# A change to a kernel

A Trainium2 kernel in raw Bass. Each change is traced through the code before it is run; then its result is given, and at the end why.

## The inputs

From the reference program:

~~~python
D_MODEL = 1024
BATCH = 1
SEQ = 512
DEPTH = 1
D_MIX = 2 * D_MODEL
SSD_INNER = D_MIX // 2
SSD_HEAD_DIM = 64
SSD_HEADS = SSD_INNER // SSD_HEAD_DIM
SSD_GROUPS = 2
SSD_HEADS_PER_GROUP = SSD_HEADS // SSD_GROUPS
SSD_STATE = 128
CONV_WIDTH = 4
CONV_DIM = SSD_INNER + 2 * SSD_GROUPS * SSD_STATE
CHUNK = 128
POOL_WINDOWS = (2, 4, 8, 16)
POOL_WIDTH = D_MIX - SSD_INNER
POOL_GROUP_DIM = POOL_WIDTH // len(POOL_WINDOWS)
IN_PROJ_DIM = SSD_INNER + CONV_DIM + SSD_HEADS + POOL_WIDTH
MEM_LEN = 256
XATTN_HEADS = 4
XATTN_HEAD_DIM = D_MODEL // XATTN_HEADS
D_FF = int(math.ceil((8 * D_MODEL / 3) / 256) * 256)
EPS = 1e-6
DEPTH_2 = 2
N_A_LAYERS = DEPTH_2 // 2
N_B_LAYERS = DEPTH_2 - N_A_LAYERS
HEAD_DIM = 64
SB_HEADS = D_MODEL // HEAD_DIM
NSA_HEADS = D_MODEL // HEAD_DIM
NSA_KV_GROUPS = 4
NSA_HPG = NSA_HEADS // NSA_KV_GROUPS
CMP_LEN = 32
CMP_STRIDE = 16
CMP_HIDDEN = 256
SEL_LEN = 64
SEL_TOPK = 16
WINDOW = 512
D_FF_2 = 4 * D_MODEL
ROPE_THETA = 500000.0
def setup_inputs(seed=0):
    out = dict(first_inputs(seed))
    for name, value in second_inputs(seed + 1).items():
        if name != "x":
            out[name + "_2"] = value
    return out
def setup_inputs(seed=0):
    import zlib
    import numpy as np
    out = dict(_drawn_inputs(seed))
    spreads = {}
    factors = {'conv_b': 2.851,
     'd_skip': 6.62,
     'ssd_norm': 4.462,
     'pool_scale': 4.826,
     'xattn_norm': 8.0,
     'mem_norm': 8.0,
     'ffn_norm': 4.197,
     'kv_norm_2': 8.0,
     'cmp_pos_2': 2.78,
     'nsa_gate_b_2': 7.194,
     'final_norm_2': 2.87}
    for name, (base, spread) in spreads.items():
        noise = np.random.default_rng([zlib.crc32(name.encode()), seed]).standard_normal(out[name].shape)
        drawn = base * np.exp(spread * noise) if base else spread * noise
        out[name] = __import__('jax').numpy.asarray(drawn.astype(out[name].dtype))
    for name, factor in factors.items():
        out[name] = (out[name] * factor).astype(out[name].dtype)
    return out
~~~

## The kernel

This version passes the check below. Parts that the changes do not touch are left out, as marked.

~~~python
import concourse.bass as bass
from concourse import mybir
import numpy as np
F = mybir.dt.float32
I32 = mybir.dt.int32
R = mybir.dt.float32r
BF = mybir.dt.bfloat16
ALU = mybir.AluOpType
ACT = mybir.ActivationFunctionType
AX = mybir.AxisListType
S, D, ML = 512, 1024, 256
NEG = -1.0e30
COLS = {}
_at = 0
for _n, _w in [("mix_norm", 8), ("conv_w", 48), ("conv_b", 12), ("ssd_norm", 8), ("pool_scale", 8),
               ("xattn_norm", 8), ("mem_norm", 8), ("ffn_norm", 8), ("kv_norm", 8), ("ng", 32),
               ("first", 8), ("final", 8), ("d_skip", 8), ("cmp_pos", 32), ("dt_bias", 16), ("a_log", 16),
# ... lines 18 to 32 left out
        at, w = CONST[name]
# ... lines 34 to 46 left out
        at = CONST["CNT"][0] + 16 * n
# ... lines 48 to 51 left out
        at = CONST["NEGM"][0] + 32 * b
# ... lines 53 to 64 left out
class Lane:
    def __init__(self):
        self.last, self.ends = None, {}
    def end(self, stage):
        self.ends[stage] = self.last
class Mark:
    def __init__(self, lane, sem, by=1):
        self.lane, self.sem, self.by, self.n, self.values, self.final = lane, sem, by, 0, {}, False
    def up(self, *key):
        self.n += self.by
        self.lane.last = (self.sem, self.n)
# ... lines 76 to 88 left out
class Skipped:
    def then_inc(self, sem, by):
        return None
class Engine:
    def __init__(self, e):
        self.e, self.seen = e, {}
# ... lines 95 to 101 left out
class Tensor(Engine):
    def __init__(self, e=None):
        super().__init__(e)
        self.matmul = e.matmul if e else self.skip
        self.transpose = e.transpose if e else self.skip
class Vector(Engine):
    def __init__(self, e=None):
        super().__init__(e)
        self.tensor_tensor = e.tensor_tensor if e else self.skip
        self.tensor_scalar = e.tensor_scalar if e else self.skip
        self.scalar_tensor_tensor = e.scalar_tensor_tensor if e else self.skip
        self.tensor_copy = e.tensor_copy if e else self.skip
        self.tensor_reduce = e.tensor_reduce if e else self.skip
        self.reduce_max = e.reduce_max if e else self.skip
        self.reciprocal = e.reciprocal if e else self.skip
        self.memset = e.memset if e else self.skip
class Scalar(Engine):
    def __init__(self, e=None):
        super().__init__(e)
        self.activation = e.activation if e else self.skip
        self.copy = e.copy if e else self.skip
        self.dma_start = e.dma_start if e else self.skip
        self.preload_act_table_set = e.preload_act_table_set if e else self.skip
class Pool(Engine):
    def __init__(self, e=None):
        super().__init__(e)
        self.tensor_tensor = e.tensor_tensor if e else self.skip
        self.tensor_scalar = e.tensor_scalar if e else self.skip
class Sync(Engine):
    def __init__(self, e=None):
        super().__init__(e)
        self.dma_start = e.dma_start if e else self.skip
class Buf:
    def __init__(self, t, *freed):
        self.t, self.freed = t, list(freed)
class Ring:
    def __init__(self, bufs):
        self.bufs, self.i = bufs, 0
    def next(self):
        b = self.bufs[self.i % len(self.bufs)]
        self.i += 1
        return b
# ... lines 144 to 149 stand in the diff
    limit = nc.sbuf_usable_end
    def size(shape, dt=F):
        n = 4 if dt != BF else 2
        for x in shape[1:]:
            n *= x
        return (n + 63) // 64 * 64
    def sb(name, shape, dt=F):
        t = nc.alloc_sbuf_tensor_at(name, shape, dt, offset=base[0])
        base[0] += size(shape, dt)
        assert base[0] <= limit, (name, base[0], limit)
        return t
    class Phase:
        def __init__(self, at, tag):
            self.at, self.tag = at, tag
        def sb(self, name, shape, dt=F):
            t = nc.alloc_sbuf_tensor_at(f"{self.tag}_{name}", shape, dt, offset=self.at)
            self.at += size(shape, dt)
            assert self.at <= limit, (name, self.at, limit)
            return t
    cols = sb("cols", [128, NCOLS])
    cst = sb("cst", [128, CONST["TRI"][0]])
    maskb = sb("maskb", [128, 4, 128], BF)
    Ib = sb("Ib", [128, 128], BF)
    small = sb("small", [128, 64])
    trir = sb("trir", [128, 2, 128], R)
# ... lines 175 to 177 left out
    WH = [sb(f"wh{i}", [128, 1024], R) for i in range(NH)]
    WL = [sb(f"wl{i}", [128, 1024], R) for i in range(NH)]
    XAT = base[0]
    X = Pair(sb("XH", [128, 8, S], R), sb("XL", [128, 8, S], R))
# ... lines 182 to 189 left out
    PH0 = base[0]
    XB = Pair(*(Phase(PH0 + 4 * 8 * S * i, f"xb{i}").sb("x", [128, 8, S], R) for i in range(2)))
    XF = Pair(*(Phase(PH0 - 64 + 4 * 8 * S * i, f"xf{i}").sb("x", [128, 8, S], R) for i in range(2)))
    XN = Pair(*(Phase(XAT + 192 + 4 * 8 * S * i, f"xn{i}").sb("x", [128, 8, S], R) for i in range(2)))
# ... lines 194 to 208 left out
    x_hi, x_lo = mark(a_, "x_hi"), mark(v_, "x_lo")
# ... lines 210 to 215 left out
        at, _ = COLS[name]
        return cols[0:p, at + k:at + k + n]
    def con(name, p0=0, p1=128, a=0, b=None):
        at, w = CONST[name]
# ... lines 220 to 230 left out
    def got(ev):
        return use[ev][0]
    def fence(e, stage):
        for lane in (pe_, v_, a_, g_):
            if lane.ends.get(stage) is not None:
                e.wait_ge(*lane.ends[stage])
# ... lines 237 to 254 left out
    def unit_pair(name, ap0, ap1):
        b, a = raw(name + "b", ap1), raw(name + "a", ap0)
        before = pairs_of.get("last")
# ... lines 258 to 264 left out
        pairs_of["last"] = name
    def wcols(w, c0, n=128, r0=0, r1=None):
        v = w[r0:(r1 if r1 is not None else w.shape[0]), :].rearrange("(k p) n -> p k n", p=128)
        return v[:, :, c0:c0 + n]
# ... lines 269 to 304 left out
    def ffn_jobs(gated, groups):
# ... lines 306 to 309 left out
        last = len(groups) - 1
# ... lines 311 to 314 left out
        for g in range(1, last + 1):
# ... lines 316 to 320 left out
        return jobs + downs(last, 0, 8)
    def ffn_units(tag, gated, groups, up, gate, down):
        for kind, g, c in ffn_jobs(gated, groups):
# ... lines 324 to 329 left out
            else:
                n, c0 = groups[g], sum(groups[:g])
                if c % (8 // n) == 0:
                    unit(f"{tag}d{g}_{c // (8 // n)}", wcols(down, 128 * c, 1024 // n, 128 * c0, 128 * (c0 + n)))
# ... lines 334 to 368 left out
    SU0 = PH0 + 65728
    SU = [Phase(SU0 + 4096 * i, "su").sb(f"s{i}", [128, 8, 128]) for i in range(2)]
# ... lines 371 to 413 left out
        a, b, q0, before = pairs_of[name]
# ... lines 415 to 448 left out
    def act_hi(e, x, tag, k, src, scale=None, n=S):
        if scale is None:
            e.copy(x.hi[:, k, 0:n], src).then_inc(*x_hi.up(tag, k))
        else:
            e.activation(x.hi[:, k, 0:n], src, ACT.Copy, scale=scale).then_inc(*x_hi.up(tag, k))
    def dve_lo(e, x, tag, k, src, scale=None, n=S):
        hi, lo = x.hi[:, k, 0:n], x.lo[:, k, 0:n]
        e.wait_ge(*x_hi.at(tag, k))
        if scale is None:
            e.tensor_tensor(lo, src, hi.bitcast(F), ALU.subtract).then_inc(*x_lo.up(tag, k))
        else:
            e.scalar_tensor_tensor(lo, src, scale, hi.bitcast(F), ALU.mult, ALU.subtract).then_inc(*x_lo.up(tag, k))
# ... lines 461 to 467 left out
    acc2 = Phase(PH0 + 90304, "n2").sb("acc2", [128, S])
    norm_eps = {"n1": 1e-6, "y": 1e-6, "xa": 1e-6, "ff": 1e-6, "one": 1e-6, "st": 1e-5, "m": 1e-5, "ns": 1e-5,
# ... lines 470 to 537 left out
    xt = Phase(PH0, "p0").sb("xt", [128, 4, D])
    xv = A["x"][0].rearrange("(i p) d -> p i d", p=128)
    p0 = Phase(PH0 + 49152, "p0")
# ... lines 541 to 544 left out
        at = CONST[name][0] - CONST["TRI"][0]
# ... lines 546 to 558 left out
    def act_start(e):
# ... lines 560 to 564 left out
        for k in range(8):
            e.wait_ge(*turned.at("x", k))
            act_hi(e, X, "mix", k, got(("x", k))[:, :], col("mix_norm", k))
# ... lines 568 to 617 left out
    def dve_start(e):
# ... lines 619 to 624 left out
        for k in range(8):
            dve_lo(e, X, "mix", k, got(("x", k))[:, :], col("mix_norm", k))
# ... lines 627 to 635 left out
        e.tensor_copy(Ib[:, :], con("I"))
# ... lines 637 to 640 left out
        e.tensor_tensor(g12, col("first", 0, 8), col("ng", 0, 8), ALU.mult).then_inc(*v_made.up("const"))
        e.wait_ge(*v_made.at("const"))
    ph = Phase(PH0, "mx")
    r1 = ph.at
    dp = Pair(ph.sb("dh", [128, 8, S], R), ph.sb("dl", [128, 8, S], R))
    ph1 = Phase(r1, "my")
# ... lines 647 to 652 left out
    yp = Pair(ph.sb("yh", [128, 4, S], R), ph.sb("yl", [128, 4, S], R))
    prev = Phase(r2, "mz").sb("prev", [128, 3, D])
# ... lines 655 to 657 left out
    early = Phase(PH0 + 4 * 8 * S * 4, "mv")
    pads5 = Ring(pads.bufs + [Buf(early.sb(f"p{i}", [128, 528])) for i in range(3)])
    sums = Ring([Buf(early.sb(f"s{i}", [128, 528])) for i in range(4)])
    halves = [Buf(ph.sb(f"ps{i}", [128, 528])) for i in range(2)]
# ... lines 662 to 665 left out
    more += [Phase(r2 + 4 * 3 * D + 4 * S * i, f"mz{i}").sb("more", [128, S]) for i in range(2)]
# ... lines 667 to 724 left out
    def plan_mix():
# ... lines 726 to 754 left out
        scr = [Buf(b.t[:, 0:512], (v_made, ("conv", 7)), (g_made, ("vsum", 7)), (a_made, ("conv", 7)))
               for b in pads.bufs + halves]
# ... lines 757 to 889 left out
    def pe_mix(e):
        for n in range(NM):
# ... lines 892 to 902 left out
            if n == 25:
                t = got(("dtsum",))
                e.wait_ge(*v_made.at("acs"))
                mm(e, t[:, 64:128], con("LAST"), tcol(2), True, True).then_inc(*scored.up("last"))
# ... lines 907 to 939 left out
    def act_mix_late(e, n):
        kind, *a = JM[n]
        if kind == "v":
            k = a[0]
            e.wait_ge(*v_made.at("pooled", k))
            act_hi(e, dp, "dp", k, got(("vo", n))[:, :])
# ... lines 946 to 958 left out
    def act_mix_evict(e, n):
# ... lines 960 to 966 left out
        elif kind == "pool":
# ... lines 968 to 971 left out
            act_hi(e, yp, f"yp{k // 4}", k % 4, got(("mix", n))[:, :], col("pool_scale", k))
# ... lines 973 to 978 left out
    def act_mix(e):
        for n in range(NM):
# ... lines 981 to 1000 left out
            if n == 26:
                e.wait_ge(*scored.at("last"))
# ... lines 1003 to 1037 left out
    def act_y(e, j):
        e.wait_ge(*v_made.at("y", j))
        e.wait_ge(*proj.at("piece", NZ[7], j))
        act_hi(e, X, "y", j, xsf[:, j, :], col("ssd_norm", j))
# ... lines 1042 to 1071 left out
    def dve_mix_conv(e, n):
# ... lines 1073 to 1085 left out
        elif kind == "pool":
            k = 2 * a[0] + a[1]
            e.wait_ge(*proj.at("mix", n))
            dve_lo(e, yp, f"yp{k // 4}", k % 4, got(("mix", n))[:, :], col("pool_scale", k))
# ... lines 1090 to 1122 left out
    def dve_mix_late(e, n):
        kind, *a = JM[n]
        if kind == "v":
# ... lines 1126 to 1136 left out
            dve_lo(e, dp, "dp", k, o[:, :])
# ... lines 1138 to 1196 left out
    def dve_y(e, j):
        e.wait_ge(*v_made.at("y", j))
        dve_lo(e, X, "y", j, xsf[:, j, :], col("ssd_norm", j))
    def dve_mix(e):
# ... lines 1201 to 1207 left out
            e.tensor_tensor(sel[r, 0, :], con("I", p, p + 48, p, p + 16), con("I", p, p + 48, p + 16, p + 32),
                            ALU.add).then_inc(*v_made.up())
            e.wait_ge(*v_made.now())
            e.tensor_tensor(sel[r, 0, :], sel[r, 0, :], con("I", p, p + 48, p + 32, p + 48), ALU.add).then_inc(
                *v_made.up())
# ... lines 1213 to 1215 left out
        e.tensor_tensor(dsel[:, :], con("I", a=0, b=16), con("I", a=32, b=48), ALU.add).then_inc(*v_made.up())
        for a in (64, 96):
            e.wait_ge(*v_made.now())
            e.tensor_tensor(dsel[:, :], dsel[:, :], con("I", a=a, b=a + 16), ALU.add).then_inc(*v_made.up())
        for n in range(NM):
# ... lines 1221 to 1243 left out
            if n == 26:
                t = got(("dtsum",))
                e.wait_ge(*scored.at("last"))
# ... lines 1247 to 1286 left out
    def pool_mix(e):
        e.wait_ge(*v_made.at("pads"))
        for k in range(8):
# ... lines 1290 to 1294 left out
            for n in range(k // 2 + 1):
                d = halves[n % 2].t if n < k // 2 else take(e, ("vsum", k))
# ... lines 1297 to 1303 left out
                src, step = d, 2 * step
        e.wait_ge(*a_made.at("decay"))
        dec = tv(6)
        for c, g in NCG:
            for k in range(4 * g, 4 * g + 4):
                e.wait_ge(*v_made.at("xc", k))
            t = take(e, ("xd", c, g))
            e.tensor_tensor(t[:, :].rearrange("p (h d) -> p h d", h=8),
                            xc[:, c, 512 * g:512 * g + 512].rearrange("p (h d) -> p h d", h=8),
                            dec[:, c, 8 * g:8 * g + 8].unsqueeze(2).to_broadcast([128, 8, 64]),
                            ALU.mult).then_inc(*g_made.up("xd", c, g))
        for i in range(10):
            if i < 8:
                for h in pair_of(i):
                    et = got(("eb", h))
                    e.wait_ge(*a_made.at("ea", h))
                    e.wait_ge(*a_made.at("conv", 10 + i // 4))
                    e.tensor_tensor(et[:, :], bc[:, 2 + i // 4, :], et[:, :], ALU.mult).then_inc(*g_made.up("ce", h))
            if i >= 3:
                pool_add(e, "y", i - 3, act_squared)
        pool_add(e, "y", 7, act_squared)
        g_.end("heads")
        pool_mix_out(e)
# ... lines 1327 to 1333 stand in the diff
        plan_sum(n)
    def plan_mix_out():
        for o in range(8):
            plan(psr.next(), ("ms", o), (v_made, ("ms", o)))
            if o == 1:
                plan_spread("y")
            if o >= 1:
                plan(tmp.next(), ("mo", o - 1), (h_new, ("ms", o - 1)))
            if o == 2:
                plan(tmp.next(), ("memsq",), (a_made, ("memroot",)))
            for k in CHUNKS[o]:
                plan(psr.next(), ("memT", k), (x_lo, ("mem", k)))
        plan(tmp.next(), ("mo", 7), (h_new, ("ms", 7)))
        plan_next("xa")
    def pe_out_piece(e, o, k0, k1):
        i = UI[f"os{o}"]
        t = take(e, ("ms", o)) if k0 == 0 else got(("ms", o))
        e.wait_ge(*w_lo.at(i))
        wh, wl = shaped(WH[i % NH], i), shaped(WL[i % NH], i)
        for k in range(k0, k1):
            e.wait_ge(*x_lo.at("y", k))
            mm(e, t[:, :], wh[:, k, :], X.hi[:, k, :], k == 0, False)
# ... lines 1356 to 1380 left out
    def act_mix_out(e):
        fence(e, "heads")
        for o in range(8):
# ... lines 1384 to 1392 left out
            if o >= 1:
                e.wait_ge(*h_new.at("ms", o - 1))
                act_hi(e, XB, "xa", o - 1, H[:, o - 1, :], col("xattn_norm", o - 1))
                act_square(e, "xa", o - 1, H[:, o - 1, :])
# ... lines 1397 to 1407 left out
            for k in CHUNKS[o]:
                e.wait_ge(*turned.at("mem", k))
                act_hi(e, mp, "mem", k, got(("memT", k))[:, 0:ML], col("mem_norm", k), ML)
        e.wait_ge(*h_new.at("ms", 7))
        act_hi(e, XB, "xa", 7, H[:, 7, :], col("xattn_norm", 7))
        act_square(e, "xa", 7, H[:, 7, :])
# ... lines 1414 to 1420 left out
    def dve_out_lo(e, o):
        e.wait_ge(*h_new.at("ms", o))
        dve_lo(e, XB, "xa", o, H[:, o, :], col("xattn_norm", o))
    def dve_mix_out(e):
        fence(e, "heads")
        for o in range(8):
            if o >= 2:
                dve_out_add(e, o - 1)
            dve_weights(e, UI[f"os{o}"] + 2)
            if o == 1:
                dve_inv(e, "y")
                dve_out_add(e, 0)
            if o >= 2:
                dve_out_lo(e, o - 2)
            if o == 2:
                e.wait_ge(*a_made.at("memsq", 1, 1))
                m2 = mst[:, 0:4].rearrange("p (i j) -> p i j", j=2)
                e.tensor_tensor(mst[:, 4:6], m2[:, :, 0], m2[:, :, 1], ALU.add).then_inc(*v_made.up("memsum"))
                e.wait_ge(*a_made.at("memroot"))
                e.reciprocal(mst[:, 6:8], mst[:, 4:6]).then_inc(*v_made.up("meminv"))
            for k in CHUNKS[o]:
                dve_lo(e, mp, "mem", k, got(("memT", k))[:, 0:ML], col("mem_norm", k), ML)
        dve_out_add(e, 7)
        dve_out_lo(e, 6)
        dve_out_lo(e, 7)
        v_.end("mix")
    def pool_mix_out(e):
# ... lines 1448 to 1454 stand in the diff
    pts = Ring([Buf(Pair(php.sb(f"h{i}", [128, 2, S], R), php.sb(f"l{i}", [128, 2, S], R))) for i in range(2)])
    sm = Ring([Buf(sb_small[:, 16 * i:16 * i + 16]) for i in range(4)])
    XS = [(h, i) for h in range(4) for i in range(4)]
    def token_plan(tag, nt):
        for t in range(nt):
            plan(psr.next(), ("tok", tag, t), (a_made, ("tok", tag, t)))
    def pe_tokens(e, tag, units, x, xtag, width, nt, k2, between={}):
        banks = [take(e, ("tok", tag, t)) for t in range(nt)]
        k = 0
        for n, name in enumerate(units):
            i = UI[name]
            e.wait_ge(*w_lo.at(i))
            wh, wl = shaped(WH[i % NH], i), shaped(WL[i % NH], i)
            for kk in range(k2):
                e.wait_ge(*x_lo.at(xtag, k))
                for t in range(nt):
                    last = n == len(units) - 1 and kk == k2 - 1
                    out, ah = banks[t][:, 0:width], x.hi[:, k, 128 * t:128 * t + 128]
                    mm(e, out, ah, wh[:, kk, :], k == 0, False)
                    mm(e, out, ah, wl[:, kk, :], False, False)
                    f = mm(e, out, x.lo[:, k, 128 * t:128 * t + 128], wh[:, kk, :], False, last)
                    if last:
                        f.then_inc(*proj.up("tok", tag, t))
# ... lines 1478 to 1500 left out
    def plan_xattn():
        for o in range(8):
            plan(psr.next(), ("mk", o), (x_lo, ("kT", o)))
            if o == 3:
                plan_spread("xa")
# ... lines 1506 to 1512 left out
        for n in range(-1, 20):
# ... lines 1514 to 1530 left out
            if n == 15:
                plan(six.next(), ("xoo", 2), (h_new, ("xa", 2)))
        plan(PS[6], ("xoo", 0), (h_new, ("xa", 0)))
        plan(NB, ("xoo", 1), (h_new, ("xa", 1)))
        for o in range(3, 8):
            plan(psr.next(), ("xoo", o), (h_new, ("xa", o)))
# ... lines 1537 to 1567 left out
    def pe_xattn_scores(e, n):
# ... lines 1569 to 1571 left out
        for kk in range(2):
            o = 2 * h + kk
            qh, ql = X.hi[:, o, 128 * i:128 * i + 128], X.lo[:, o, 128 * i:128 * i + 128]
            mm(e, t[:, 0:ML], qh, KT.hi[:, o, :], kk == 0, False)
            mm(e, t[:, 0:ML], qh, KT.lo[:, o, :], False, False)
            f = mm(e, t[:, 0:ML], ql, KT.hi[:, o, :], False, kk == 1)
# ... lines 1578 to 1594 left out
    def pe_xattn(e):
        for o in range(8):
            t = take(e, ("mk", o))
            project(e, f"mk{o}", mp, "mem", t[:, 0:ML], ("mk", o), n=ML)
            if o == 1:
                pe_sum(e, "xa")
            if o == 3:
                pe_spread(e, "xa")
        for blk in range(2):
            pe_tokens(e, f"mv{blk}", [f"mv{blk}{kk}" for kk in range(4)], mp, "mem", 512, 2, 2)
        for o in range(2):
            t = take(e, ("xq", o))
            project(e, f"xq{o}", XB, "xa", t[:, :], ("xq", o))
# ... lines 1608 to 1625 left out
        pe_.end("xa")
    def act_xattn_q(e, o):
        e.wait_ge(*v_made.at("xq", o))
        act_hi(e, X, "xq", o, got(("xqs", o))[:, :])
    def act_xattn(e):
        act_weights(e, UI["mk2"])
        fence(e, "mix")
        for o in range(8):
            act_weights(e, UI[f"mk{o}"] + 2)
            if o == 2:
                act_root(e, "xa")
            if o == 4:
                act_rs(e, "xa", [(v_made, ("ms", 7))])
            if o >= 1:
                e.wait_ge(*proj.at("mk", o - 1))
                act_hi(e, KT, "kT", o - 1, got(("mk", o - 1))[:, 0:ML], n=ML)
        for blk in range(2):
            for kk in range(4):
                act_weights(e, UI[f"mv{blk}{kk}"] + 2)
                if blk == 0 and kk == 0:
                    e.wait_ge(*proj.at("mk", 7))
                    act_hi(e, KT, "kT", 7, got(("mk", 7))[:, 0:ML], n=ML)
# ... lines 1648 to 1651 left out
        for n in range(-1, 21):
# ... lines 1653 to 1659 left out
            if 0 <= n < 16:
                w, pt = got(("xm", n)), take(e, ("xp", n))
                e.wait_ge(*v_made.at("xm", n))
                e.activation(pt[:, 0:ML], got(("xs", n))[:, 0:ML], ACT.Exp, bias=w[:, 1:2], scale=1.0 / 16,
# ... lines 1664 to 1670 left out
            if n >= 8 and n % 4 == 0:
                h = (n - 8) // 4
                for m in range(2):
                    e.wait_ge(*mixed.at("xv", h, m))
                    act_hi(e, X, "xo", 2 * h + m, got(("xo", h, m))[:, :])
        for o in range(8):
            act_weights(e, UI[f"xo{o}"] + 2)
            if o >= 1:
                e.wait_ge(*h_new.at("xa", o - 1))
                if o == 1:
                    e.wait_ge(*proj.at("xq", 7))
                act_hi(e, XF, "ff", o - 1, H[:, o - 1, :], col("ffn_norm", o - 1))
                act_square(e, "ff", o - 1, H[:, o - 1, :])
                act_turned_in(e, "ff", o - 1, col("ffn_norm", o - 1))
        e.wait_ge(*h_new.at("xa", 7))
        act_hi(e, XF, "ff", 7, H[:, 7, :], col("ffn_norm", 7))
        act_square(e, "ff", 7, H[:, 7, :])
        act_turned_in(e, "ff", 7, col("ffn_norm", 7))
        a_.end("xa")
    def dve_xattn_q(e, o):
        t = take(e, ("xqs", o))
        e.wait_ge(*proj.at("xq", o))
        scaled(e, "xa", t[:, :], got(("xq", o))).then_inc(*v_made.up("xq", o))
    def dve_xattn_ql(e, o):
        e.wait_ge(*v_made.at("xq", o))
        dve_lo(e, X, "xq", o, got(("xqs", o))[:, :])
    def dve_xattn(e):
        dve_weights(e, UI["mk2"])
        fence(e, "mix")
        for o in range(8):
            dve_weights(e, UI[f"mk{o}"] + 2)
            if o == 2:
                dve_inv(e, "xa")
            if o >= 1:
                dve_lo(e, KT, "kT", o - 1, got(("mk", o - 1))[:, 0:ML], n=ML)
        for blk in range(2):
            for kk in range(4):
                dve_weights(e, UI[f"mv{blk}{kk}"] + 2)
                if blk == 0 and kk == 0:
                    dve_lo(e, KT, "kT", 7, got(("mk", 7))[:, 0:ML], n=ML)
# ... lines 1711 to 1719 left out
        for n in range(-1, 21):
            u, half = xq_of(n)
            left = 1 + (n + 1) // 2 if n % 2 and 1 <= n <= 11 else None
            if 0 <= n < 16:
                t, w = got(("xs", n)), take(e, ("xm", n))
                e.wait_ge(*scored.at("xs", n))
                e.reduce_max(w[:, 0:1], t[:, 0:ML], AX.X).then_inc(*v_made.up())
# ... lines 1727 to 1734 left out
            if 1 <= n < 17:
# ... lines 1736 to 1740 left out
                e.tensor_scalar(pt[:, 0:ML], pt[:, 0:ML], w[:, 3:4], None, ALU.mult).then_inc(*v_made.up("xp", b))
# ... lines 1742 to 1750 left out
            if n >= 8 and n % 4 == 0:
                h = (n - 8) // 4
                for m in range(2):
                    dve_lo(e, X, "xo", 2 * h + m, got(("xo", h, m))[:, :])
        def out(o):
            e.wait_ge(*proj.at("xoo", o))
            e.wait_ge(*act_squared.at("xa", o))
            add_h(e, "xa", "ms", o, got(("xoo", o))[:, :])
        def low(o):
            e.wait_ge(*h_new.at("xa", o))
            dve_lo(e, XF, "ff", o, H[:, o, :], col("ffn_norm", o))
# ... lines 1762 to 1770 left out
        v_.end("xa")
    def pool_xattn(e):
# ... lines 1773 to 1776 left out
        g_.end("xa")
# ... lines 1778 to 1780 left out
    T3 = Pair(*(Phase(PH0 + 32768 + 1024 * NT3 * i, f"tu{i}").sb("t", [128, NT3, 256], R) for i in range(2)))
    TT0 = PH0 + 32768 + 2048 * NT3 + 192
    TT = Pair(*(Phase(TT0 + 1024 * (16 - NT3) * i, f"tt{i}").sb("t", [128, 16 - NT3, 256], R) for i in range(2)))
# ... lines 1784 to 1789 left out
    pht = Phase(SU0 + 8192, "tp")
# ... lines 1791 to 1809 left out
        e.tensor_tensor(t[2], b2[1], b1[1], ALU.subtract).then_inc(*g_made.up())
        e.wait_ge(*n)
        e.tensor_tensor(t[3], b2[0], t[1], ALU.subtract).then_inc(*g_made.up("turned", tag, j))
    def act_combined(e, tag, j):
        e.wait_ge(*g_made.at("turned", tag, j))
        n = tt_planes(j)
        if n == 3:
            e.copy(T3.hi[:, j, :], turned_at[j][:, 3, :]).then_inc(*x_hi.up())
        at = tt_slot(j, 0)
        e.copy(TT.hi[:, at:at + n, :], turned_at[j][:, 0:n, :]).then_inc(*x_hi.up("t" + tag, j))
    def dve_combined(e, tag, j):
        e.wait_ge(*x_hi.at("t" + tag, j))
        n = tt_planes(j)
        if n == 3:
            e.tensor_tensor(T3.lo[:, j, :], turned_at[j][:, 3, :], T3.hi[:, j, :].bitcast(F), ALU.subtract).then_inc(
                *x_lo.up())
        at = tt_slot(j, 0)
        e.tensor_tensor(TT.lo[:, at:at + n, :], turned_at[j][:, 0:n, :], TT.hi[:, at:at + n, :].bitcast(F),
                        ALU.subtract).then_inc(*x_lo.up("t" + tag, j))
    class Ffn:
        def __init__(self, tag, groups, norm, x, at, was, readers, halves=False):
            self.tag, self.groups, self.norm, self.was, self.readers = tag, groups, norm, was, readers
# ... lines 1832 to 1837 stand in the diff
            for kind, g, c in self.jobs:
                if kind == "down":
                    self.units.append(f"{tag}d{g}_{c // (8 // groups[g])}")
                else:
                    self.units.append(f"{tag}{kind[0]}p{c}" if kind[-1] == "s" else f"{tag}{kind[0]}{c}")
            self.last = len(groups) - 1
            self.last_up = max(n for n, j in enumerate(self.jobs) if j[0] in ("up", "ups"))
            self.last_down = {j[1]: n for n, j in enumerate(self.jobs) if j[0] == "down"}
            self.steps = {n: [] for n in range(len(self.jobs) + 5)}
            for n, (kind, g, c) in enumerate(self.jobs):
                if kind[-1] == "s":
                    quick = kind == "gates" or self.jobs[n + 1][0] != "down" and self.jobs[n + 2][0] != "down" or g == 0
                    for step, lag in zip(("sum_b", "scale_a", "scale_b", "act_a", "act_b", "low_a", "low_b"),
                                         (1, 1, 1, 1, 1, 2, 2) if quick else (1, 1, 2, 2, 3, 3, 4)):
                        self.steps[n + lag].append((step, n))
                elif kind == "up":
                    self.steps[max(n + 1, 2)].append(("act_a", n))
                    self.steps[max(n + 2, 3)].append(("low_a", n))
            for steps in self.steps.values():
                steps.sort(key=lambda s: s[0] != "sum_b")
        def first(self, n):
            return UI[self.units[n] + (":22" if self.paired(n) else "")]
        def paired(self, n):
            return self.jobs[n][0][-1] == "s"
        def c0(self, g):
            return sum(self.groups[:g])
        def plan_evict(self, n):
            kind, g, c = self.jobs[n]
            if kind in ("gate", "gates"):
                for m in range(2 if kind == "gates" else 1):
                    plan(tiles.next(), (self.tag, "sil", c + m), (v_made, (self.tag, "hid", c + m)))
            elif kind in ("up", "ups"):
                for m in range(2 if kind == "ups" else 1):
                    plan(tiles.next(), (self.tag, "up", c + m), (x_lo, (f"{self.tag}{g}", c + m - self.c0(g))))
# ... lines 1872 to 1886 left out
        def product(self, e, n, part, q, w, out, x, first):
            e.wait_ge(*w_lo.at(q))
            wh, wl = shaped(WH[q % NH], q), shaped(WL[q % NH], q)
            for j in range(4):
                xh, xl = x(j)
                k = w + j if U[q][0] != "unit" else w + 2 * j
                mm(e, out, wh[:, k, :], xh, first and j == 0, False)
# ... lines 1894 to 1896 left out
        def pe_pair(self, e, n):
            tag, t = self.tag, "t" + self.norm_tag()
            A_, C_ = take(e, (tag, "A", n)), take(e, (tag, "C", n))
            q = self.first(n)
# ... lines 1901 to 1920 left out
            done(2)
            e.wait_ge(*a_made.at(tag, "p5", n))
            self.product(e, n, "p3", q + 3, 0, C_[:, 256:512], block(1, 256), False)
            e.wait_ge(*a_made.at(tag, "p6", n))
            self.product(e, n, "p7", q + 3, 4, A_[:, 0:256], combined(2), False)
            done(3)
            if not proj.final:
                proj.name(tag, n)
        def pe(self, e):
            for n, (kind, g, c) in enumerate(self.jobs):
                key = self.tag, n
                if kind == "down":
                    t = take(e, key)
                    per = 8 // self.groups[g]
                    project(e, self.units[n], self.hid[g % 2], f"{self.tag}{g}", t[:, :], key, nk=self.groups[g],
                            c=128 * (c % per))
                elif self.paired(n):
                    self.pe_pair(e, n)
                else:
                    t = take(e, key)
                    project(e, self.units[n], self.x, self.norm_tag(), t[:, :], key)
                if n == 0:
                    pe_sum(e, self.norm)
# ... lines 1944 to 1949 stand in the diff
            t = got((self.tag, "sil", c))
            e.wait_ge(*v_made.at(*ready))
            e.activation(t[:, :], t[:, :], ACT.Silu).then_inc(*a_made.up(self.tag, "sil", c))
        def act_hidden(self, e, g, c):
# ... lines 1954 to 1960 stand in the diff
                self.act_silu(e, c, (self.tag, n))
            elif kind == "down" and g == self.last:
                e.wait_ge(*h_new.at(f"{self.tag}{g}", c))
                after(e, c)
        def act_steps(self, e, n):
            for step, b in self.steps[n]:
                kind, g, c = self.jobs[b]
                m = int(step[-1] == "b")
                if kind == "gates" and step[:5] == "scale":
                    self.act_silu(e, c + m, (self.tag, step, b))
                elif kind in ("up", "ups") and step[:3] == "act":
                    self.act_hidden(e, g, c + m)
        def act_pair(self, e, n):
            tag, q = self.tag, self.first(n)
            A_, C_ = got((tag, "A", n)), got((tag, "C", n))
            before = [b for b in range(n) if self.paired(b)]
            act_weights(e, q + 4)
            e.wait_ge(*proj.at(tag, "p1", n))
            if before:
                e.wait_ge(*v_made.at(tag, "sum_a", before[-1]))
                e.wait_ge(*v_made.at(tag, "sum_b", before[-1]))
            e.copy(Q4[:, 0:2, :], A_[:, :]).then_inc(*a_made.up(tag, "p1", n))
            e.wait_ge(*proj.at(tag, "p5", n))
# ... lines 1984 to 1987 left out
        def act(self, e, before, after=None):
            fence(e, before)
            for n, (kind, g, c) in enumerate(self.jobs):
# ... lines 1991 to 1996 left out
                act_weights(e, self.first(n) + 3)
# ... lines 1998 to 2013 left out
            e.tensor_tensor(t[:, :].rearrange("p (a t) -> p a t", a=2), Q4[:, 0::2, :],
                            got((tag, "C", n))[:, :].rearrange("p (a t) -> p a t", a=2), ALU.add).then_inc(
                *v_made.up(tag, "sum_a", n))
        def dve_step(self, e, step, n):
            tag, m = self.tag, int(step[-1] == "b")
            kind, g, c = self.jobs[n]
            if step == "sum_b":
                t = take(e, self.tile(n, 1))
                e.wait_ge(*proj.at(tag, n))
                e.wait_ge(*a_made.at(tag, "p5", n))
                u3 = got((tag, "A", n))[:, 0:256].unsqueeze(1).to_broadcast([128, 2, 256])
                e.tensor_tensor(t[:, :].rearrange("p (a t) -> p a t", a=2), Q4[:, 1::2, :], u3, ALU.add).then_inc(
                    *v_made.up(tag, "sum_b", n))
                return
            t = got(self.tile(n, m))
            if step[:5] == "scale":
                e.wait_ge(*a_made.at("rs", self.norm))
                e.wait_ge(*v_made.at(tag, "sum_" + step[-1], n))
                e.tensor_tensor(t[:, :], t[:, :], rs[:, :], ALU.mult).then_inc(*v_made.up(tag, step, n))
                if m and not v_made.final:
                    v_made.name(tag, n)
            elif kind == "ups" and step[:3] == "act":
# ... lines 2036 to 2042 stand in the diff
                e.wait_ge(*a_made.at("f", "sil", c))
                f = e.tensor_tensor(t[:, :], t[:, :], got(("f", "sil", c))[:, :], ALU.mult)
            else:
                f = e.scalar_tensor_tensor(t[:, :], t[:, :], 0.0, t[:, :], ALU.max, ALU.mult)
            f.then_inc(*v_made.up(self.tag, "hid", c))
            e.wait_ge(*v_made.at(self.tag, "hid", c))
        def dve_evict(self, e, n, after):
            kind, g, c = self.jobs[n]
            tag = f"{self.tag}{g}"
            if kind in ("gate", "up"):
                t = take(e, self.tile(n, 0))
                e.wait_ge(*proj.at(self.tag, n))
                scaled(e, self.norm, t[:, :], got((self.tag, n))).then_inc(*v_made.up(self.tag, n))
                if kind == "up":
                    e.wait_ge(*v_made.at(self.tag, n))
                    self.dve_hidden(e, c)
            elif kind == "down":
                e.wait_ge(*proj.at(self.tag, n))
                if g == 0:
                    e.wait_ge(*act_squared.at(self.norm, c))
                    e.wait_ge(*a_made.at("tb", self.norm_tag(), c))
                    e.wait_ge(*x_lo.at(self.norm_tag(), c))
                add_h(e, tag, f"{self.tag}{g - 1}" if g else self.was, c, got((self.tag, n))[:, :])
                if g == self.last and c >= 1:
                    e.wait_ge(*h_new.at(tag, c - 1))
                    after(e, c - 1)
        def dve(self, e, before, after=None):
            fence(e, before)
            for n, (kind, g, c) in enumerate(self.jobs):
# ... lines 2072 to 2075 left out
                dve_weights(e, self.first(n) + 3)
# ... lines 2077 to 2086 left out
                if self.paired(n):
                    dve_weights(e, self.first(n) + 6)
# ... lines 2089 to 2092 left out
            if after:
                e.wait_ge(*h_new.at(f"{self.tag}{self.last}", 7))
                after(e, 7)
            v_.end(self.tag)
        def pool(self, e, after=None):
# ... lines 2098 to 2107 left out
    def act_before_stick(e, k):
        if k == 0:
            e.wait_ge(*proj.at("f", ff.last_up))
        act_hi(e, XB, "st", k, H[:, k, :], g12[:, k:k + 1])
        act_square(e, "st", k, H[:, k, :])
        t = take(e, ("gx", k)) if k else acc2
        e.activation(t[:, :], H[:, k, :], ACT.Square, scale=col("first", k)).then_inc(*a_made.up("gx", k))
# ... lines 2115 to 2121 left out
    def dve_before_stick(e, k):
        dve_lo(e, XB, "st", k, H[:, k, :], g12[:, k:k + 1])
    def act_both(e, k):
        if k == 0:
            e.wait_ge(*proj.at("m", fm.last_up))
        act_hi(e, XB, "kv", k, H[:, k, :], col("kv_norm", k))
        act_square(e, "ns", k, H[:, k, :])
    def dve_both(e, k):
        dve_lo(e, XB, "kv", k, H[:, k, :], col("kv_norm", k))
    ph = Phase(XAT, "st")
    q_s = ph.sb("q", [128, 8, S])
    k_s = ph.sb("k", [128, 8, S])
    XO = Pair(*(Phase(XAT + 4 * 8 * S * i, f"so{i}").sb("x", [128, 8, S], R) for i in range(2)))
    ph = Phase(PH0 + 32768, "st")
    v_s = ph.sb("v", [128, 4, D])
    rs1 = Phase(PH0 + 96256, "st").sb("rs1", [128, S])
# ... lines 2138 to 2142 left out
    Lh = [Ring([Buf(ph.sb(f"Lh{j}", [128, 2, wl_[j]], R))]) for j in range(3)]
    Ll = [Ring([Buf(ph.sb(f"Ll{j}", [128, 2, wl_[j]], R))]) for j in range(3)]
    phr = Phase(RS0 + 2 * 4 * S, "sr")
    after = [(mixed, ("spread", "one"))]
# ... lines 2147 to 2154 left out
    def ends(t):
# ... lines 2156 to 2238 left out
        for kb, at, w, q0 in pieces(j):
# ... lines 2240 to 2251 left out
    def pe_stick_cum(e, n):
        j = ST[n][1]
        for part in parts(n):
# ... lines 2255 to 2257 left out
            for m in heads_of(part):
# ... lines 2259 to 2264 left out
                elif j == 1:
                    for x in (got(("Lh", n - 1)), got(("Ll", n - 1))):
                        f = mm(e, t[:, 0:256].rearrange("p (b t) -> p b t", t=128), trir[:, 1, :],
                               ends(x[:, m:m + 1, 0:512])[:, 0, :, :], False, True)
# ... lines 2269 to 2277 left out
        for kb, at, w, q0 in pieces(j):
# ... lines 2279 to 2324 left out
    def act_stick(e):
# ... lines 2326 to 2353 left out
        for n in range(-1, NST + 3):
# ... lines 2355 to 2370 left out
            if 4 <= n < 12:
# ... lines 2372 to 2374 left out
                e.activation(H[:, k, :], H[:, k, :], ACT.Copy, scale=col("first", k)).then_inc(*a_made.up("first", k))
            if n >= 5 and n % 3 == 2:
                c = n // 3 - 1
                e.wait_ge(*mixed.at("so", 3 * c + 2))
                act_hi(e, XO, "so", c, got(("so", c))[:, :])
# ... lines 2380 to 2383 left out
        for o in range(8):
            act_weights(e, UI[f"so{o}"] + 2)
            if o >= 1:
                e.wait_ge(*h_new.at("st", o - 1))
                act_hi(e, XF, "m", o - 1, H[:, o - 1, :], col("ng", 8 + o - 1))
# ... lines 2389 to 2391 left out
        act_hi(e, XF, "m", 7, H[:, 7, :], col("ng", 15))
# ... lines 2393 to 2409 left out
        hi, lo = got(("Lh", n)), take(e, ("Ll", n))
# ... lines 2411 to 2418 left out
        hi, lo = sum_parts(n)
        e.wait_ge(*g_made.at("hi_sum", n))
        e.tensor_tensor(lo, got(("sum", n))[:, :, :], hi.bitcast(F), ALU.subtract).then_inc(*v_made.up("lo_sum", n))
    def pool_stick_sum(e, n):
# ... lines 2423 to 2425 left out
        else:
            e.wait_ge(*v_made.at("lo", n - 1, 0))
            e.wait_ge(*v_made.at("lo_sum", n - 1))
            hi, lo = (ends(t[:, :, 0:512]) for t in (got(("Lh", n - 1)), got(("Ll", n - 1))))
# ... lines 2430 to 2445 left out
    def dve_stick(e):
# ... lines 2447 to 2465 left out
        for n in range(-1, NST + 3):
# ... lines 2467 to 2483 left out
            if n >= 5 and n % 3 == 2:
                c = n // 3 - 1
                dve_lo(e, XO, "so", c, got(("so", c))[:, :])
# ... lines 2487 to 2494 left out
        def low(o):
            e.wait_ge(*h_new.at("st", o))
            dve_lo(e, XF, "m", o, H[:, o, :], col("ng", 8 + o))
# ... lines 2498 to 2507 left out
    def pool_stick(e):
        for n in range(NST):
# ... lines 2510 to 2516 left out
            if 4 <= n < 12:
                k = n - 4
                e.wait_ge(*a_made.at("first", k))
# ... lines 2520 to 2530 left out
    ff = Ffn("f", GU, "ff", XF, XAT, "xa", [(v_made, ("xq", 7))])
    fm = Ffn("m", [4] * 8, "m", XF, XAT, "st", [(g_made, ("fe", 7))])
    fn = Ffn("n", [4] * 8, "n", XN, PH0, "ns", [(v_made, ("nq", 7))], halves=True)
    ph = Phase(PH0 + 8 * S * 8, "ns")
    X2 = ph.sb("x2", [128, 2, 4, 512])
    pkh, pkl = Phase(PH0 + 8 * S * 8, "nk"), Phase(ph.at, "nk")
    kd = [Pair(pkh.sb(f"{w}h", [128, 4, S], R), pkl.sb(f"{w}l", [128, 4, S], R)) for w in ("ks", "kw")]
    ph = Phase(pkl.at, "ns")
# ... lines 2539 to 2551 left out
    phx = Phase(XAT, "nt")
# ... lines 2553 to 2556 left out
    ptc = Phase(RS0, "nc").sb("ptc", [128, 4, S])
    phe = Phase(r3 + 4 * 2 * S, "ne")
# ... lines 2559 to 2725 left out
        cc, at = c // 4, 32 * (c % 4)
# ... lines 2727 to 2747 left out
    def pe_nsa_scores(e, n):
# ... lines 2749 to 2754 left out
        for qp, kp, first in ((XB.hi, k.hi, True), (XB.hi, k.lo, False), (XB.lo, k.hi, False)):
            for i, a in part:
                N = 128 * (i + 1)
                for m in range(2):
                    p = slice(64 * m, 64 * m + 64)
                    mm(e, bk[m][:, a:a + N], qp[p, c, 128 * i:128 * i + 128], kp[p, g, 0:N], first and a == 0, False)
# ... lines 2761 to 2872 left out
        e.tensor_tensor(gsel[:, :], con("I", 0, 128, 16, 64), con("I", 0, 128, 80, 128), ALU.add)
# ... lines 2874 to 2961 left out
    def act_nsa(e):
        fence(e, "m")
        def queries_in(k):
            act_hi(e, X, "nq", k, H[:, k, :], col("ng", 16 + k))
# ... lines 2966 to 2996 left out
        def out(c):
            e.wait_ge(*mixed.at("nv", 8 * c + 7))
            act_hi(e, XB, "no", c, got(("no", c))[:, :])
# ... lines 3000 to 3024 left out
        for o in range(8):
            act_weights(e, UI[f"no{o}"] + 2)
            if o >= 1:
                e.wait_ge(*h_new.at("ns", o - 1))
                act_hi(e, XN, "n", o - 1, H[:, o - 1, :], col("ng", 24 + o - 1))
# ... lines 3030 to 3032 left out
        act_hi(e, XN, "n", 7, H[:, 7, :], col("ng", 31))
# ... lines 3034 to 3073 left out
        w, at, P_, i = got(("nm", n)), 16 * (1 + kind) + 2 * c, len(part), part[0][0]
# ... lines 3075 to 3096 left out
    def dve_nsa(e):
        fence(e, "m")
        def queries_in(k):
            dve_lo(e, X, "nq", k, H[:, k, :], col("ng", 16 + k))
# ... lines 3101 to 3188 left out
        def out(c):
            dve_lo(e, XB, "no", c, got(("no", c))[:, :])
# ... lines 3191 to 3231 left out
        def low(o):
            e.wait_ge(*h_new.at("ns", o))
            dve_lo(e, XN, "n", o, H[:, o, :], col("ng", 24 + o))
# ... lines 3235 to 3269 left out
    hg = Phase(PH0 + 4 * 8 * S * 4, "fi").sb("hg", [128, 8, S])
    ot = Phase(PH0 + 32960, "fi").sb("ot", [128, 4, D])
    TAILS = [(h, c) for h in range(2) for c in range(8)]
    def turned_after(s):
        return [] if s < 3 or s % 2 == 0 else [(s - 3) // 2] if s < 15 else [6, 7]
    def tokens(h, n=256):
        return slice(n * h, n * h + n)
    def plan_tail():
        for s, (h, c) in enumerate(TAILS):
            plan(psr.next(), ("last", h, c), (h_new, ("end", h, c)))
            for j in turned_after(s):
                plan(psr.next(), ("ht", j), ((v_made if j >= 6 else a_made), ("ht", j)))
            if c == 0:
                if h == 0:
                    plan(acc, ("acc", "end"))
            elif s < 15:
                plan(sqr.next(), ("sq", "end", s), (g_made, ("acc", "end", s)))
            else:
                plan(sqr.next(), ("sq", "end", s))
        for h in range(2):
            plan(NB, ("sum", "end", h), (a_made, ("root", "end", h)))
    def pe_last_piece(e, h, c):
# ... lines 3292 to 3298 stand in the diff
            e.wait_ge(*x_lo.at(f"n{fn.last}", k))
            xh, xl = hid.hi[:, k, tokens(h)], hid.lo[:, k, tokens(h)]
            mm(e, t[:, 0:256], wh[:, k, at:at + 128], xh, k == 0, False)
            mm(e, t[:, 0:256], wh[:, k, at:at + 128], xl, False, False)
            f = mm(e, t[:, 0:256], wl[:, k, at:at + 128], xh, False, k == 3)
        f.then_inc(*proj.up("last", h, c))
    def pe_tail_turn(e, j):
        h, p = j // 4, j % 4
        t = take(e, ("ht", j))
        e.wait_ge(*v_made.at("hg", h, 2 * p + 1))
        turns(e, t, [(256 * i + 128 * m, 128, hg[:, 2 * p + m, 256 * h + 128 * i:256 * h + 128 * i + 128], con("I"))
                     for i in range(2) for m in range(2)]).then_inc(*turned.up("h", j))
    def pe_tail_sum(e, h):
        t, a = take(e, ("sum", "end", h)), got(("acc", "end"))
        e.wait_ge(*g_made.at("acc", "end", 8 * h + 7 - h))
        for i in range(2):
            f = mm(e, t[:, 2 * h + i:2 * h + i + 1], a[:, 256 * h + 128 * i:256 * h + 128 * i + 128],
                   con("ONES", b=1), h == 0 or i == 0, h == 0)
        if h:
            e.wait_ge(*act_squared.at("end", 15))
            for i in range(2):
                f = mm(e, t[:, 2 + i:3 + i], got(("sq", "end", 15))[:, 128 * i:128 * i + 128], con("ONES", b=1),
# ... lines 3321 to 3354 left out
    def act_tail(e):
        act_weights(e, UI[f"nd{fn.last}_3"])
# ... lines 3357 to 3376 left out
    def dve_tail(e):
        dve_weights(e, UI[f"nd{fn.last}_3"])
        for s, (h, c) in enumerate(TAILS):
            e.wait_ge(*h_new.at(f"n{fn.last - 1}", c))
            e.wait_ge(*proj.at("last", h, c))
            e.tensor_tensor(H[:, c, tokens(h)], H[:, c, tokens(h)], got(("last", h, c))[:, 0:256], ALU.add).then_inc(
# ... lines 3383 to 3434 left out
    fn.plan()
    plan_tail()
    def tensor_program(e):
# ... lines 3438 to 3444 left out
        fn.pe(e)
        pe_tail(e)
    def vector_program(e):
# ... lines 3448 to 3451 left out
        ff.dve(e, "xa", dve_before_stick)
# ... lines 3453 to 3455 left out
        fn.dve(e, "ns")
        dve_tail(e)
    def scalar_program(e):
# ... lines 3459 to 3462 left out
        ff.act(e, "xa", act_before_stick)
# ... lines 3464 to 3466 left out
        fn.act(e, "ns")
        act_tail(e)
    def pool_program(e):
# ... lines 3470 to 3475 left out
        fn.pool(e)
# ... lines 3477 to 3523 left out
def columns(a):
    c = np.zeros((128, NCOLS), np.float32)
    def put(name, v):
        at, w = COLS[name]
# ... lines 3528 to 3530 left out
    for name, v in (("mix_norm", a["mix_norm"]), ("conv_b", a["conv_b"]), ("ssd_norm", a["ssd_norm"]),
                    ("pool_scale", a["pool_scale"]), ("xattn_norm", a["xattn_norm"]),
                    ("mem_norm", a["mem_norm"]), ("ffn_norm", a["ffn_norm"]), ("kv_norm", a["kv_norm_2"]),
                    ("first", a["final_norm"]), ("final", a["final_norm_2"]), ("ng", a["norm_gain_2"]),
# ... lines 3535 to 3555 left out
~~~

## The check

Each version is built for the chip and then run in the instruction-level simulator with its race detector on. The run must end, and the outputs must be finite and agree with the reference within bounds. A version can fail by a data race, a semaphore race, a deadlock, NaN or inf, wrong values, a read of memory that it has not written, or a refusal by the build. The simulator fills memory that was never written with NaN and refuses most reads of bytes that still belong to an earlier tile.

## Change 1, to the kernel above

~~~diff
--- before.py
+++ after.py
@@ -144,6 +144,12 @@
 class Pair:
     def __init__(self, hi, lo):
         self.hi, self.lo = hi, lo
+class Rows:
+    def __init__(self, first, rest):
+        self.first, self.rest = first, rest
+    def __getitem__(self, at):
+        p, k, n = at
+        return self.rest[p, k - 1, n] if k else self.first[p, n]
 def program(nc, A, cols_d, const_d, out_d):
     NR, NH = 5, 4
     base = [(nc.sbuf_base + 63) // 64 * 64]
@@ -1327,7 +1333,9 @@
     mst = Phase(PH0 + 92672, "mm").sb("mst", [128, 8])
     mt = Phase(PH0 + 4 * 8 * S * 4 + 8192, "mm").sb("mt", [128, 2, D])
     phm = Phase(PH0 + 4 * 8 * S * 2, "mm")
-    mp = Pair(phm.sb("mh", [128, 8, ML], R), phm.sb("ml", [128, 8, ML], R))
+    m0 = [phm.sb(f"m{i}", [128, ML], R) for i in range(2)]
+    phm = Phase(phm.at + 192, "mm")
+    mp = Pair(*(Rows(m0[i], phm.sb(f"mr{i}", [128, 7, ML], R)) for i in range(2)))
     CHUNKS = {o: {4: range(0, 2), 5: range(2, 5), 6: range(5, 8)}.get(o, ()) for o in range(8)}
     def plan_next(n):
         plan_squares(n)
@@ -1448,7 +1456,7 @@
         for o in range(8):
             pool_add(e, "xa", o, act_squared)
         g_.end("mix")
-    ph = Phase(PH0 + 2 * 4 * 8 * S + 2 * 4 * 8 * ML, "xa")
+    ph = Phase(PH0 + 2 * 4 * 8 * S + 2 * 4 * 8 * ML + 256, "xa")
     KT = Pair(ph.sb("kh", [128, 8, ML], R), ph.sb("kl", [128, 8, ML], R))
     VT = Pair(ph.sb("vh", [128, 2, D], R), ph.sb("vl", [128, 2, D], R))
     php = Phase(PH0 + 2 * 4 * 8 * S, "xp")
@@ -1832,6 +1840,9 @@
             self.x = x
             ph = Phase(at, f"f{tag}")
             self.hid = [Pair(ph.sb(f"h{i}", [128, 4, S], R), ph.sb(f"l{i}", [128, 4, S], R)) for i in range(2)]
+            if halves:
+                h, lo = [Phase(at + 16384 + 8192 * i + 192, f"f{tag}").sb(f"e{i}", [128, 4, S], R) for i in range(2)]
+                self.ends = Pair(Rows(self.hid[1].hi[:, 0, :], h[:, 1:4, :]), Rows(self.hid[1].lo[:, 0, :], lo[:, 1:4, :]))
             self.jobs, self.units = ffn_jobs(tag == "f", groups), []
             if halves:
                 self.jobs = self.jobs[:-8]
@@ -1944,6 +1955,8 @@
                 if n == 1:
                     pe_spread(e, self.norm)
             pe_.end(self.tag)
+        def tile_of(self, g):
+            return self.ends if self.tag == "n" and g == self.last else self.hid[g % 2]
         def norm_tag(self):
             return {"f": "ff", "m": "m", "n": "n"}[self.tag]
         def act_silu(self, e, c, ready):
@@ -1954,7 +1967,7 @@
             e.wait_ge(*v_made.at(self.tag, "hid", c))
             if g >= 2:
                 e.wait_ge(*proj.at(self.tag, self.last_down[g - 2]))
-            act_hi(e, self.hid[g % 2], f"{self.tag}{g}", c - self.c0(g), got((self.tag, "up", c))[:, :])
+            act_hi(e, self.tile_of(g), f"{self.tag}{g}", c - self.c0(g), got((self.tag, "up", c))[:, :])
         def act_evict(self, e, n, after):
             kind, g, c = self.jobs[n]
             if kind == "gate":
@@ -2036,7 +2049,7 @@
                 e.wait_ge(*v_made.at(tag, "scale_" + step[-1], n))
                 self.dve_hidden(e, c + m)
             elif kind == "ups" or kind == "up" and step[:3] == "low":
-                dve_lo(e, self.hid[g % 2], f"{tag}{g}", c + m - self.c0(g), t[:, :])
+                dve_lo(e, self.tile_of(g), f"{tag}{g}", c + m - self.c0(g), t[:, :])
         def dve_hidden(self, e, c):
             t = got((self.tag, "up", c))
             if self.tag == "f":
@@ -3292,7 +3305,7 @@
         i = UI[f"nd{fn.last}_{c // 2}"]
         at = 128 * (c % 2)
         t = take(e, ("last", h, c))
-        hid = fn.hid[fn.last % 2]
+        hid = fn.ends
         e.wait_ge(*w_lo.at(i))
         wh, wl = shaped(WH[i % NH], i), shaped(WL[i % NH], i)
         for k in range(4):
~~~

### Trace

1. The diff, hunk by hunk.
   - `Rows` is new: row 0 comes from `first`, row k from `rest[p, k - 1, n]`.
   - `mp` (hi and lo, 8 rows of 256 fp32r) becomes two single rows `m0`, a gap of 192 bytes, then two 7-row tensors.
   - The `"xa"` phase that holds `KT` and `VT` starts 256 bytes later.
   - `Ffn.__init__`, for `halves`, adds tensors `e0`, `e1` over `hid[1]`, shifted by 192 bytes, and a `Rows` pair `ends`.
   - `tile_of(g)` gives `ends` for tag "n" at the last group, otherwise `hid[g % 2]`.
   - `act_hidden` and the `low` step of `dve_step` write through `tile_of`.
   - `pe_last_piece` reads `fn.ends`.
   - No semaphore or PSUM bank changes.

2. Can `Rows.__getitem__` meet an index it cannot handle? It needs three items and an integer k. The printed users are `x.hi[:, k, 0:n]` in `act_hi` and `dve_lo`, `x.hi[:, k, 128 * t:128 * t + 128]` in `pe_tokens`, and `hid.hi[:, k, tokens(h)]`. All pass integers. `project(e, f"mk{o}", mp, ...)` has its body left out, so nothing more is said of it. For k=0 the view is [128, n]; for k=7 of `mp` it is `rest[:, 6, :]`, the last of seven rows. Each operand keeps 128 partitions, unit step and dtype R, and `hi.bitcast(F)` acts on a sliced view as before. Every address stays a multiple of 4.

3. Layout of `mp`, in bytes from PH0. `phm` starts at 4*8*512*2 = 32768. `m0` takes 32768..33792 and 33792..34816. The next phase starts at 34816+192 = 35008. `mr0` takes 7*1024 = 7168 bytes, 35008..42176, and `mr1` 42176..49344. No two of the four overlap. Writers `act_hi(e, mp, "mem", k, ...)` and `dve_lo(e, mp, "mem", k, ...)` cover k = 0..7, since CHUNKS is 0..1, 2..4, 5..7. Readers go through the same object.

4. Does `mp` now run into `KT`? The "xa" phase starts at 32768+16384+256 = 49408, and `mp` ends at 49344. There are 64 bytes between them. `KT` takes 49408..65792, `VT` 65792..82176. `mt` occupies 73728..81920, under `VT` as it was under the old one. `act_xattn` and `dve_xattn` both call `fence(e, "mix")` ahead of every write to KT or VT. Tensors in the lines left out after `VT` cannot be placed. `php`'s `pts` take 4*4096 bytes from 32768 to 49152, still inside the old `mp` area and below `KT`. Nothing printed closes against this hunk.

5. Layout of the last FFN. `fn` is built with `at` = PH0, groups [4] * 8, `halves=True`. Each [128, 4, 512] tensor is 8192 bytes. From PH0: hid[0].hi 0..8192, hid[0].lo 8192..16384, hid[1].hi 16384..24576, hid[1].lo 24576..32768. The new tensors start at `at + 16384 + 8192 * i + 192`: e0 is 16576..24768, e1 is 24768..32960.

6. Rows of `ends`, worked out one by one (2048 bytes each).
   - hi row 0, hid[1].hi row 0: 16384..18432.
   - hi row 1, `h[:, 1:4, :]` index 0: 18624..20672.
   - hi row 2: 20672..22720.
   - hi row 3: 22720..24768.
   - lo row 0, hid[1].lo row 0: 24576..26624.
   - lo row 1: 26816..28864; row 2: 28864..30912; row 3: 30912..32960.
   Is hi row 3 apart from lo row 0? It is not: 24576..24768 belongs to both. That is 192 bytes, 48 fp32 words. Hi row 3 holds tokens 464..511 of hidden chunk 31 there, and lo row 0 holds tokens 0..47 of chunk 28. In `mp` both row-0 pieces were placed ahead of the shift; here lo row 0 remains at the unshifted base while the hi rows move up.

7. Are both rows live at once? `fn.last` is 7. `act_hi(e, self.tile_of(g), ..., c - self.c0(g), ...)` with g=7, c0=28 writes hi rows 0..3 for c=28..31, and `dve_lo(e, self.tile_of(g), ...)` writes the lo rows. The last group's downs were cut by `self.jobs[:-8]`, so the reader is `pe_last_piece`. For each (h, c) it runs k = 0..3, using `hid.hi[:, k, tokens(h)]` and `hid.lo[:, k, tokens(h)]`. It reads lo row 0 tokens 0..255 for all eight c of h=0, and hi row 3 tokens 256..511 for all eight of h=1. Both must hold true values through the tail, and they cannot.

8. Which write comes last, and is it ordered? Chunk 28 gets its `low` step on VectorE at most 4 jobs after its own. Chunk 31's ACT copy waits on `v_made.at(self.tag, "hid", c)` with c=31, a later VectorE result in a job order whose printed part does not put it ahead. The Trainium skill's ScalarE/VectorE queue statement is strict FIFO, for issue. For completion the code's own `fence` waits only on each lane's last increment, across different semaphores, so the version that passes already takes a later increment as covering earlier work on that lane. On that footing the hi row 3 write follows the lo row 0 write in order, and lo row 0 tokens 0..47 become the high parts of chunk 31. With the opposite order hi row 3 tokens 464..511 would instead hold small residues, also wrong.

9. Could PE race with the ACT write? The first matmuls of piece (0, 0) wait on `x_lo.at("n7", 0)`, `w_lo.at(i)` and the bank from `take`. The wait for k=3 comes afterwards. Whether the bank's release or the `w_lo` value lies after chunk 31's low part on the VectorE lane depends on `ffn_jobs` and `psr`, whose lines are left out. Downs of group 6 probably stand between and give that order. A race is thus possible, not shown.

10. Size of the error. A low part is the fp32r rounding residue; it is replaced by full-size hidden values of other tokens. The product `wh[:, k, at:at + 128]` with `xl` then adds a whole 128-row product to tokens 0..47 in all eight output chunks. The final norm does not remove it. All values stay finite.

11. The 192 bytes past 32768: lo row 3 covers T3.hi's first 48 words of plane 0. It is written for c=31 after its hidden value, which comes from the last pair's `proj`, so PE's product reads of T3 are finished. `ot` starts at PH0+32960, exactly the end. Group 5's readers of `hid[1]` are covered by `proj.at(self.tag, self.last_down[g - 2])`, the shifted rows included.

12. Weighing. The overlap of hi row 3 with lo row 0 is certain on every schedule and spoils the output for tokens 0..47 (or 464..511). A reported race over the same bytes is second, resting on unprinted job order. The `mp` and `KT` moves look sound. The forecast is finite but wrong values.

Verdict before the run: it gives wrong values (chance of passing: 4 in 100).

### Result

The version failed with a data race.

~~~text
RaceCondition: Single-core race (core 0)
WRITE(fn_e0_180) without proper synchronization with prior op READ(fn_l1_179) which is PE instruction #11738, but this WRITE is only synchronized with PE instructions through #11712.
Prior Instruction I-13642 :  PE Matmult out=[dt.float32@ps0_set:[[512, 128], [1, 256]]] in=[dt.float32r@fn_l1_179_set:[[2048, 128], [1, 256]], dt.float32r@wh0_61_set:[[1024, 128], [1, 128]]] start_tensor_calc=False stop_tensor_calc=False tile_size=(128, 128) tile_position=(0, 0) 
Current Instruction I-22114 : ACT TensorCopy wait:S[dve_made]>=981 out=[dt.float32r@fn_e0_180_set+1536:[[2048, 128], [1, 512]]] in=[dt.float32@tp_up3_147_set:[[512, 128], [1, 512]]]  update:S[x_hi]++1
~~~

## Trying a fix

Steps 6 and 9 found this: ACT I-22114 writes row 3 of `fn_e0_180` (+1536), while PE I-13642 (#11738) reads row 0 of `fn_l1_179`, 192 shared bytes, ordered only through #11712. Low row 0 must leave high row 3; `lo[:, 0, :]` supplies that within the same total.

~~~diff
--- before.py
+++ after.py
@@ -1843,5 +1843,5 @@
             if halves:
                 h, lo = [Phase(at + 16384 + 8192 * i + 192, f"f{tag}").sb(f"e{i}", [128, 4, S], R) for i in range(2)]
-                self.ends = Pair(Rows(self.hid[1].hi[:, 0, :], h[:, 1:4, :]), Rows(self.hid[1].lo[:, 0, :], lo[:, 1:4, :]))
+                self.ends = Pair(Rows(self.hid[1].hi[:, 0, :], h[:, 1:4, :]), Rows(lo[:, 0, :], lo[:, 1:4, :]))
             self.jobs, self.units = ffn_jobs(tag == "f", groups), []
             if halves:
~~~

Low row 0 now takes PH0+24768..26816, directly after high row 3 and directly before low row 1, so the eight rows are disjoint and every reader through `fn.ends` follows. The end stays at 32960, where `ot` begins. Reuse of `hid[1]` still waits for group 5's downs. The remaining risk is low row 3 over the first 192 bytes of `T3.hi`, whose last readers should precede chunk 31's `proj`, and anything in left-out lines that the stopped run never reached. Chance of passing: 88 in 100.

The patched version passed the check.

The run confirms that moving low row 0 removes the race; the patched version was not run on a chip. The patch cures the fault with no added wait, but gives up the unshifted place of low row 0. "Steps 6 and 9 found this" is too strong for step 9, which called a race "possible, not shown". The `mp` and `KT` hunk was not tested alone. That the last readers of `T3.hi` come before the write of low row 3 rests on lines left out; the passing run reported no fault there.

## Why change 1 failed

The deciding rule, from the message, is that a write over bytes already read needs an order after that read. `act_hidden` waits on `"hid"` and, for the last group, on the downs of group 5; neither covers a tail read. Before the change no such order was needed, because the high and low rows shared no bytes.

A chip would be harmed (not run): lo row 0 and hi row 3 are both needed by the tail, and one storage area cannot hold both.

The trace in hindsight. Steps 5 to 7 found the shared 192 bytes. Step 9 went wrong: "Downs of group 6 probably stand between and give that order. A race is thus possible, not shown." It guessed that earlier PE work would hold the tail read until chunk 31 was written. The code shows `e.wait_ge(*x_lo.at(f"n{fn.last}", k))` inside the k loop, so of the low rows k=0 waits for row 0 alone, and `act_hidden` has no wait on any tail read. The message shows the read first, so neither the bank nor the weights gave the order that step 9 guessed.

Step 12 then ranked wrong values first, although those values show only when outputs are compared, while an unordered pair stops the run at the access. Step 8 settled the order of the two writes only, not of the write against the read. Step 10's "in all eight output chunks" is false for this run: the message puts a read of lo row 0 before the write of hi row 3, so that output piece still read the true low part. The spoiled tokens of step 12 stand all the same: the k=3 matmuls of the first piece wait for low row 3, which is written after hi row 3, and matmuls run in program order, so the seven later pieces of h=0 would read the overwritten bytes.

The byte sums in steps 3 to 6 and 11 recount correctly. The wrong values named as the first fault were not reached by this run, and the patched version has neither that overlap nor this race.

To carry over. When rows of a hi/lo pair are re-placed so that two of them share bytes, take each reader row by row and look for a wait that orders it against the write of the other row. If no wait, direct or through other engines, orders the two either way, forecast the race ahead of wrong values.
